# A change to a kernel

A Trainium2 kernel in Tile. Each change is traced through the code before it is run; then its result is given, and at the end why.

## The inputs

From the reference program:

~~~python
D_MODEL = 1024
BATCH = 1
SEQ = 512
DEPTH = 1
N_MIXERS = 4
QBLOCK = 128
NORM_EPS = 1e-6
NEG_BIG = -1e30
F32 = jnp.float32
DA_HEADS = 8
DA_HEAD_DIM = 64
DA_IN_WIDTH = 3 * DA_HEADS * 2 * DA_HEAD_DIM
NSA_HEADS = 16
NSA_KV_GROUPS = 2
NSA_HEAD_DIM = 64
NSA_QBLOCK = 64
CMP_BLOCK = 32
CMP_STRIDE = 16
CMP_HIDDEN = 256
SEL_BLOCK = 64
N_SELECT = 8
WINDOW = 512
NSA_IN_WIDTH = NSA_HEADS * NSA_HEAD_DIM + 6 * NSA_KV_GROUPS * NSA_HEAD_DIM + 3 * NSA_HEADS
GDN_HEADS = 8
GDN_HEAD_DIM = 128
GDN_CHUNK = 64
GDN_IN_WIDTH = 4 * GDN_HEADS * GDN_HEAD_DIM + 2 * GDN_HEADS
CONV_WIDTH = 4
LRU_WIDTH = D_MODEL
LRU_BLOCKS = 4
LRU_C = 8.0
N_GROUPS = 4
EXPERTS_PER_GROUP = 4
N_EXPERTS = N_GROUPS * EXPERTS_PER_GROUP
TOP_K_IN_GROUP = 2
D_EXPERT = 512
CTX_LEN = 256
GRID_W = 64
F_WIDTH = D_MODEL // 2
F_GROUPS = 4
F_GROUP_DIM = F_WIDTH // F_GROUPS
HEAD_DIM = 64
NA_WIDTH = D_MODEL - F_WIDTH
NA_HEADS = NA_WIDTH // HEAD_DIM
MIX_WIDTH = F_WIDTH + NA_WIDTH
WIN_ROWS_MAX = 8
def setup_inputs(seed=0):
    out = dict(first_inputs(seed))
    for name, value in second_inputs(seed + 1).items():
        if name != "x":
            out[name + "_2"] = value
    return out
def setup_inputs(seed=0):
    import zlib
    import numpy as np
    out = dict(_drawn_inputs(seed))
    spreads = {}
    factors = {'norm_ffn': 2.993,
     'da_q_norm': 4.668,
     'da_k_norm': 3.983,
     'da_lambda_q1': 2.874,
     'da_lambda_k2': 7.724,
     'da_subln': 3.412,
     'moe_b_group': 4.564,
     'moe_b_router': 8.0,
     'ctx_2': 2.855,
     'norm_g_2': 7.559,
     'b_ada_2': 3.702,
     'q_norm_g_2': 8.0,
     'k_norm_g_2': 8.0,
     'rel_bias_2': 40.174}
    for name, (base, spread) in spreads.items():
        noise = np.random.default_rng([zlib.crc32(name.encode()), seed]).standard_normal(out[name].shape)
        drawn = base * np.exp(spread * noise) if base else spread * noise
        out[name] = jnp.asarray(drawn.astype(out[name].dtype))
    for name, factor in factors.items():
        out[name] = (out[name] * factor).astype(out[name].dtype)
    return out
~~~

## The kernel

This version passes the check below. Parts that the changes do not touch are left out, as marked.

~~~python
import math
from contextlib import ExitStack
import numpy as np
import concourse.bass as bass
import concourse.tile as tile
from concourse import mybir
from concourse._compat import with_exitstack
F16 = mybir.dt.float16
F32 = mybir.dt.float32
I32 = mybir.dt.int32
AF = mybir.ActivationFunctionType
ALU = mybir.AluOpType
AX = mybir.AxisListType
PSUM = bass.MemoryType.PSUM
DRAM = bass.MemoryType.DRAM
P = 128
T = 512
D = 1024
NT = 4
KD = 8
EPS = 1e-6
NEG = -1e30
SW = 256.0
NE = 16
CAP = 96
NHALF = 257
def _table(items):
    t, n = {}, 0
    for name, w in items:
        t[name] = (n, n + w)
        n += w
    return t, n
COLS, NSMALL = _table((("qg", 1), ("kg", 1), ("subln", 1), ("g2", 8), ("cx", 8), ("cc", 8),
                       ("bada", 24), ("lam", 256), ("rb", 20), ("wr", 160), ("gffn", 8)))
CC, NCST = _table((("ident", 128), ("tri", 128), ("iota", CAP), ("lt4", 16), ("rc", 20), ("e96", NE), ("sel", 2),
                   ("hs", 8), ("gqs", 8), ("gks", 8)))
MASTER0 = 256.0
def _consts():
    c = np.zeros((P, NCST), np.float32)
    def put(name, a):
        c[:, CC[name][0]:CC[name][1]] = np.broadcast_to(np.asarray(a, np.float32), (P, CC[name][1] - CC[name][0]))
# ... lines 42 to 50 left out
        cs = np.clip(qc - 8, 0, 48)
# ... lines 52 to 57 left out
    put("rc", np.concatenate([3.0 - np.arange(4), np.tile(1.0 - np.arange(4), 4)]))
# ... lines 59 to 68 left out
    cs = np.concatenate([np.cos(ang), -np.sin(ang[:, :256])], 1)
    cs = cs.reshape(2, P, 513).transpose(1, 0, 2).reshape(P, 1026)
# ... lines 71 to 77 left out
def _window(rel):
    q = np.arange(P)
    k = np.arange(256)
    dr = k[None, :] % 8 - q[:, None] % 8 + 7
    dc = np.clip(k[None, :] // 8 - 8 - q[:, None] // 8, -15, 15) + 15
    return rel[:, dr, dc].transpose(1, 0, 2).reshape(P, 8 * 256)
@with_exitstack
def block_kernel(ctx: ExitStack, tc: tile.TileContext, a, out, dbg=None):
    nc = tc.nc
    const = ctx.enter_context(tc.tile_pool(name="const", bufs=1))
    big = ctx.enter_context(tc.tile_pool(name="big", bufs=1))
    wk = ctx.enter_context(tc.tile_pool(name="wk", bufs=1))
    tiny = ctx.enter_context(tc.tile_pool(name="tiny", bufs=3))
    psm = ctx.enter_context(tc.tile_pool(name="psm", bufs=3, space=PSUM))
    pst = ctx.enter_context(tc.tile_pool(name="pst", bufs=2, space=PSUM))
    pss = ctx.enter_context(tc.tile_pool(name="pss", bufs=3, space=PSUM))
    dram = ctx.enter_context(tc.tile_pool(name="dram", bufs=1, space=DRAM))
    def bank(kind, name):
        return {"mm": psm, "tp": pst, "sc": pss}[kind].tile([P, 512], F32, tag=kind, name=name)
    def slot(name, dt=F32):
        t = big.tile([P, 2048], F32, tag="slot", bufs=18, name=name)
        return t if dt == F32 else t.bitcast(dt)
    class View:
        def __init__(self, parts):
            self.parts, self.n = parts, parts[0].shape[1]
        def __getitem__(self, idx):
            k = idx[1]
            if isinstance(k, slice):
                assert (k.stop - 1) // self.n == k.start // self.n
                i = k.start // self.n
                return self.parts[i][(idx[0], slice(k.start - i * self.n, k.stop - i * self.n)) + idx[2:]]
            return self.parts[k // self.n][(idx[0], k % self.n) + idx[2:]]
    def rows(name, n=NT):
        return View([slot(f"{name}{i}").rearrange("p (t d) -> p t d", t=2) for i in range(n // 2)])
    def hl_slots(name):
        ts = [slot(f"{name}{i}", F16).rearrange("p (v k t) -> p v k t", v=2, k=4) for i in range(2)]
        return ts, View([t[:, 0] for t in ts]), View([t[:, 1] for t in ts])
    def w4(name, dt=F32):
        t = wk.tile([P, D], F32, tag="w4", bufs=5, name=name)
        return t if dt == F32 else t.bitcast(dt)
    def w2(name):
        return wk.tile([P, 512], F32, tag="w2", bufs=6, name=name)
    def sqt(name):
        return wk.tile([P, 512], F32, tag="sq", bufs=2, name=name)
    def h15(name):
        return wk.tile([P, 768], F16, tag="h15", bufs=5, name=name)
    def mm(o, lhsT, rhs, start, stop):
        nc.tensor.matmul(o, lhsT=lhsT, rhs=rhs, start=start, stop=stop)
    def mm3(o, lh, ll, rh, rl, first, last):
        mm(o, lh, rh, first, False)
        mm(o, lh, rl, False, False)
        mm(o, ll, rh, False, last)
    def stt(o, in0, sc, in1, op0=ALU.mult, op1=ALU.add):
        return nc.vector.scalar_tensor_tensor(o, in0, sc, in1, op0=op0, op1=op1)
    def hilo(h, l, src, scale=1.0):
        nc.scalar.activation(h, src, AF.Copy, scale=scale)
        if isinstance(scale, float) and scale == 1.0:
            return nc.vector.tensor_tensor(l, src, h, op=ALU.subtract)
        return stt(l, src, scale, h, op1=ALU.subtract)
    x_in = rows("x_in")
    cst = const.tile([P, NCST], F32, name="cst")
    gmixB = w4("gmixB")
    sm = const.tile([P, NSMALL], F32, name="sm")
    def S(name, i=0, n=1):
        lo = COLS[name][0]
        return sm[:, lo + i:lo + i + n]
    def K(name, i=0, n=None):
        lo, hi = CC[name]
        return cst[:, lo + i:(hi if n is None else lo + i + n)]
    ident = K("ident")
    mhalf = const.tile([P, 8], F32, name="mhalf")
    nc.gpsimd.memset(mhalf, -0.5)
    def load(src, name, parts=1, q=None, between=()):
        n = 2048 // src.shape[2]
        ts = [slot(f"{name}{i}") for i in range(-(-src.shape[1] // n))]
        step = max(n // parts, 1)
        for i in range(0, src.shape[1], step):
            w = min(step, src.shape[1] - i)
            o = ts[i // n][:, i % n * src.shape[2]:(i % n + w) * src.shape[2]].rearrange("p (k n) -> p k n", k=w)
            (q or nc.sync).dma_start(o, src[:, i:i + w])
            if i // step < len(between):
                between[i // step]()
        return ts
    def cols(w, c):
        return w[:, c * 512:(c + 1) * 512].rearrange("(k p) n -> p k n", p=P)
    def rsqrt(ss, n, mult, eps, name):
        u = tiny.tile([P, n], F32, tag=f"rs{n}", name=name + "u")
        nc.vector.tensor_scalar(u, ss, mult, eps, op0=ALU.mult, op1=ALU.add)
        r = tiny.tile([P, n], F32, tag=f"rr{n}", name=name + "r")
        nc.gpsimd.tensor_tensor(r, u, mhalf[:, :n], op=ALU.pow)
        return r
    def row_squares(src, name):
        ss = tiny.tile([P, 1], F32, tag="ss", name=name + "ss")
        junk = sqt(name + "j").bitcast(F16)
        nc.scalar.activation(junk, src, AF.Square, accum_out=ss)
        return ss
    def row_rstd(src, name, scale=1.0):
        ss = row_squares(src, name)
        return rsqrt(ss, 1, 1.0 / (D * scale * scale), EPS / (scale * scale), name)
    def transpose_to(o, in_, n=P):
        nc.tensor.transpose(o, in_, ident[:n, :n])
    def flip_half(src, h, l, t, nm, scale, g):
        pt = bank("tp", f"{nm}{t}{g}")
        for k in range(4):
            transpose_to(pt[:, k * P:(k + 1) * P], src[:, (g * 4 + k) * P:(g * 4 + k + 1) * P])
        o = (slice(None), slice(g * 4, g * 4 + 4), slice(t * P, (t + 1) * P))
        hilo(h[o], l[o], pt.rearrange("p (k t) -> p k t", k=4), scale)
    def flip_rows(src, h, l, t, nm, scale):
        for g in range(2):
            flip_half(src, h, l, t, nm, scale, g)
    class Fill:
        def __init__(self, gen, total):
            self.gen, self.total, self.done, self.live = gen, total, 0, True
        def step(self, n=1):
            for _ in range(n):
                if self.live:
                    try:
                        next(self.gen)
                        self.done += 1
                    except StopIteration:
                        self.live = False
        def upto(self, frac):
            while self.live and self.done < frac * self.total:
                self.step()
        def drain(self):
            while self.live:
                self.step()
    def run_all(*gens):
        for g in gens:
            for _ in g:
                pass
    class Weights:
        def __init__(self, src, name, scale=SW, parts=1, q=None, between=(), pool=()):
            self.r = load(src, name, parts, q, between)
            self.s = []
            self.name, self.scale, self.pool, self.i = name, scale, pool, 0
            self.pieces = 2 * len(self.r)
        def piece(self, n=1):
            for _ in range(n):
                if self.i == self.pieces:
                    return
                f, c = self.i // 2, slice(self.i % 2 * 1024, self.i % 2 * 1024 + 1024)
                if len(self.s) == f:
                    self.s.append(slot(f"{self.name}s{f}", F16).rearrange("p (v n) -> p v n", v=2))
                h, l, r = self.s[f][:, 0, c], self.s[f][:, 1, c], self.r[f][:, c]
                if self.i in self.pool:
                    nc.scalar.activation(r, r, AF.Copy, scale=self.scale)
                    nc.scalar.activation(h, r, AF.Copy)
                    nc.gpsimd.tensor_tensor(l, r, h, op=ALU.subtract)
                else:
                    hilo(h, l, r, self.scale)
                self.i += 1
        @property
        def w(self):
            self.piece(self.pieces)
            return [View([t[:, v].rearrange("p (k n) -> p k n", n=512) for t in self.s]) for v in range(2)]
    DQ = 1.0 / (64.0 * SW)
    def heads_norm(ps, o, name, desc):
        sq = sqt(name + "sq")
        nc.scalar.activation(sq, ps, AF.Square)
        ss = tiny.tile([P, 8], F32, tag="ss8", name=name + "ss8")
        nc.vector.reduce_sum(ss, sq.rearrange("p (h d) -> p h d", d=64), axis=AX.X)
        r = rsqrt(ss, 8, 1.0 / 64, EPS / (desc * desc), name)
        return lambda: nc.vector.tensor_tensor(o.rearrange("p (h d) -> p h d", d=64), ps.rearrange("p (h d) -> p h d", d=64),
                                               r[:, :, None].to_broadcast([P, 8, 64]), op=ALU.mult)
    def pairs_T(nats, gain, th, tl, name):
        n = len(nats) * P
        for j in range(4):
            pt = bank("tp", f"{name}p{j}")
            for t, nat in enumerate(nats):
                transpose_to(pt[:, t * P:(t + 1) * P], nat[:, j * P:(j + 1) * P])
            hilo(th[:, j, :n], tl[:, j, :n], pt[:, :n], gain(j))
            yield
    def project(ah, al, t, w, name, kk=range(KD), every=KD, dense=False, then=()):
        ps = bank("sc" if dense and (t + dense) % 2 == 0 else "mm", name)
        s = slice(t * P, (t + 1) * P)
        for i, k in enumerate(kk):
            mm3(ps, ah[:, k, s], al[:, k, s], w[0][:, k, :], w[1][:, k, :], k == kk[0], k == kk[-1])
            if i % every == every - 1 and k != kk[-1]:
                yield
                while then:
                    then.pop()()
        return ps
    def turn(norm, nat, s, o, row=None):
        def go():
            norm()
            if row is not None:
                v = nat.rearrange("p (h d) -> p h d", d=64)
                nc.vector.tensor_tensor(v, v, row[:, None, :].to_broadcast([P, 8, 64]), op=ALU.mult)
            hilo(s[:, :512], s[:, 512:], nat, 64.0 if row is None else 1.0)
            nc.sync.dma_start_transpose(o, s)
        return go
    def proj_heads(ah, al, n, w, gain, th, tl, desc, nm, nxt, every, late, done=None, dense=False, pop=1, turned=None, row=None):
        nats = []
        scale = []
# ... lines 273 to 291 left out
    def proj_plain(ah, al, n, w, evac, nm, nxt, every, late, dense=False):
        for t in range(n):
            ps = yield from project(ah, al, t, w.w, f"{nm}{t}", every=every, dense=dense)
            if t == 0 and late:
                yield from late.pop()
            evac(t, ps)
            if nxt:
                nxt.piece(-(-4 // n))
            yield
    _, hTh, hTl = hl_slots("hT")
    W = {}
    start = ExitStack()
    start.enter_context(tc.manual_schedule())
    def load_x(t):
        nc.sync.dma_start(x_in[:, t, :], a["x"][t * P:(t + 1) * P, :])
# ... lines 307 to 314 left out
    def x_scale(t):
        rs0[t] = row_rstd(x_in[:, t, :], f"n{t}")
    def x_norm(t):
        stt(x_in[:, t, :], x_in[:, t, :], rs0[t], gmixB, op1=ALU.mult)
    def x_flip(t, g):
        flip_half(x_in[:, t, :], hTh, hTl, t, "hp", 64.0, g)
    def q0_part(t, p):
        if p == 0:
            q0ps[t] = bank("sc" if t == 3 else "mm", f"q0{t}")
        w = W["q0"].s[p // 2].rearrange("p v (k n) -> p v k n", n=512)
        ts = slice(t * P, (t + 1) * P)
        for k in (2 * p, 2 * p + 1):
            mm3(q0ps[t], hTh[:, k, ts], hTl[:, k, ts], w[:, 0, k % 4, :], w[:, 1, k % 4, :], k == 0, k == KD - 1)
    def x_half(t):
        x_flip(t, 0)
        x_flip(t, 1)
# ... lines 331 to 359 left out
    lp = const.tile([P, 2], F32, name="lp")
# ... lines 361 to 364 left out
    csil = const.tile([P, KD, 32], F32, name="csil")
# ... lines 366 to 368 left out
    le = const.tile([P, 2], F32, name="le")
    nc.scalar.activation(le, lp, AF.Exp)
    lam = const.tile([P, 1], F32, name="lam")
    lt = const.tile([P, 1], F32, name="lt")
    nc.vector.tensor_sub(lt, le[:, 0:1], le[:, 1:2])
    nc.vector.tensor_scalar(lam, lt, 0.2, -1.0, op0=ALU.add, op1=ALU.mult)
    gq = const.tile([P, 8], F32, name="gq")
    gk = const.tile([P, 8], F32, name="gk")
# ... lines 377 to 380 left out
    wog = const.tile([P, 1], F32, name="wog")
    nc.vector.tensor_scalar_mul(wog, S("subln"), 0.8 * SW)
    tri = const.tile([P, P], F16, name="tri")
    nc.vector.tensor_copy(tri, K("tri"))
    ones = const.tile([P, P], F16, name="ones")
    nc.gpsimd.memset(ones, 1.0)
    misc = const.tile([P, 1152], F32, tag="misc", name="misc_a")
# ... lines 388 to 393 left out
    QK = [None, None]
# ... lines 395 to 408 left out
        def evac(t, ps):
            hilo(vh[:, t, :], vl[:, t, :], ps, 1.0 / SW)
        yield from proj_plain(hTh, hTl, NT, W[f"v{hf}"], evac, f"v{hf}", nxt, every, late, not hf)
    def qkslot(hf):
        QK[hf] = [slot(f"{x}k{hf}", F16).rearrange("p (v j t) -> p v j t", v=2, j=4) for x in "qk"]
    def attention(hf, fill, last=None):
        qh, ql, kh, kl = (x[:, v] for x in QK[hf] for v in range(2))
        vh, vl = vx[hf][:, 0], vx[hf][:, 1]
        steps = [(h, i) for h in range(4) for i in range(NT)]
# ... lines 418 to 420 left out
        def scores(h, i):
            n = P * (i + 1)
            nm = f"{hf * 4 + h}{i}"
            pscs = [bank("sc", f"s{nm}{c}") for c in range(2)]
            for step in range(3):
                for c in range(2):
                    r = slice(c * 64, c * 64 + 64)
                    A = (qh, qh, ql)[step]
                    B = (kh, kl, kh)[step]
                    mm(pscs[c][:, :n], A[r, h, i * P:(i + 1) * P], B[r, h, :n], step == 0, step == 2)
            st[h, i] = pscs
        def soft1(h, i):
# ... lines 433 to 436 left out
            if i == 0:
                sums_h[h] = tiny.tile([P, 2, 4], F32, tag="sums", name="sums" + nm)
            sums = sums_h[h]
            pex = []
            for c, ps in enumerate(st[h, i]):
                z = w2(f"z{nm}{c}")
                mx = tiny.tile([P, 1], F32, tag="mx", name=f"mx{nm}{c}")
# ... lines 444 to 448 left out
        def soft2(h, i):
            n = P * (i + 1)
            nm = f"{hf * 4 + h}{i}"
            pex, sums = st[h, i], sums_h[h]
            rho = tiny.tile([P, 1], F32, tag="rho", name="rho" + nm)
            nc.vector.reciprocal(rho, sums[:, 1, i:i + 1])
            nc.vector.tensor_scalar(rho, rho, sums[:, 0, i:i + 1], lam, op0=ALU.mult, op1=ALU.mult)
            stt(pex[0][:, :n], pex[1][:, :n], rho, pex[0][:, :n])
            st[h, i] = pex[0]
        def flip(h, i):
            n = P * (i + 1)
            nm = f"{hf * 4 + h}{i}"
            pd = st[h, i]
            pt = bank("tp", "pt" + nm)
            for b in range(i + 1):
                transpose_to(pt[:, b * P:(b + 1) * P], pd[:, b * P:(b + 1) * P])
            pth, ptl = h15("pth" + nm), h15("ptl" + nm)
            hilo(pth[:, :n], ptl[:, :n], pt[:, :n], 256.0)
            st[h, i] = (pth, ptl)
        def values(h, i):
            if i == 0:
                pos[h] = bank("mm", f"o{hf * 4 + h}")
            pth, ptl = st.pop((h, i))
            hs = slice(h * P, (h + 1) * P)
            for b in range(i + 1):
                bs = slice(b * P, (b + 1) * P)
                mm3(pos[h][:, i * P:(i + 1) * P], pth[:, bs], ptl[:, bs], vh[:, b, hs], vl[:, b, hs], b == 0, b == i)
        def norm_o(h):
# ... lines 477 to 480 left out
            ss = tiny.tile([P, 4], F32, tag="oss", name=f"oss{head}")
            nc.vector.reduce_sum(ss, sq.rearrange("p (h d) -> p h d", d=P), axis=AX.X)
            ep = tiny.tile([P, 4], F32, tag="oep", name=f"oep{head}")
# ... lines 484 to 488 left out
        def scale_o(h):
            head = hf * 4 + h
            po, r = pos[h]
            on = w2(f"on{head}")
            nc.vector.tensor_tensor(on.rearrange("p (h d) -> p h d", d=P), po.rearrange("p (h d) -> p h d", d=P),
                                    r[:, :, None].to_broadcast([P, 4, P]), op=ALU.mult)
            pos[h] = on
        def flip_o(h):
            head = hf * 4 + h
            on = pos.pop(h)
            pt = bank("tp", f"ot{head}")
            for i in range(NT):
                transpose_to(pt[:, i * P:(i + 1) * P], on[:, i * P:(i + 1) * P])
            hilo(oTh[:, head, :].rearrange("p (c r) -> p c r", r=8), oTl[:, head, :].rearrange("p (c r) -> p c r", r=8),
                 pt.rearrange("p (r c) -> p c r", r=8))
# ... lines 504 to 526 left out
    mod = const.tile([P, 24, 2], F32, name="mod")
    aff = const.tile([P, 2, KD], F32, name="aff")
# ... lines 529 to 531 left out
        ps = bank("sc", f"adap{n}")
# ... lines 533 to 545 left out
    def modulated():
        ada = {n: modulation(n) for n in range(4)}
        order = (2, 3, 0, 1)
        for n in order[:2]:
            next(ada[n])
        for i in range(4):
            yield from ada[order[i]]
            if i + 2 < 4:
                next(ada[order[i + 2]])
            if i == 3:
                for v in range(2):
                    stt(aff[:, v, :], mod[:, 8:16, v], 1.0, S("g2", 0, 8), op0=ALU.add, op1=ALU.mult)
# ... lines 558 to 564 left out
    def both():
        for i, _ in enumerate(proj_qkv(1, 2, None)):
            if i % 4 == 0:
                side.step()
            yield
# ... lines 570 to 572 left out
    XP = rows("XP")
    yps = {}
    def out_part(t, c, half, kk):
        if kk[0] == 0:
            yps[t, c] = bank("sc" if half and c else "mm", f"y{half}{t}{c}")
        s = slice(t * P, (t + 1) * P)
        wh, wl = ws[half].w
        for k in kk:
            mm3(yps[t, c], oTh[:, half * 4 + k, s], oTl[:, half * 4 + k, s], wh[:, 2 * k + c, :], wl[:, 2 * k + c, :], k == 0, k == 3)
    def out_add(t, c):
        cs = slice(c * 512, (c + 1) * 512)
        stt(XP[:, t, cs], yps[t, c], 1.0 / (64.0 * SW), XP[:, t, cs])
    def out_rows(t, c, half):
        out_part(t, c, half, [0, 1])
        if half == 0:
            yield
        out_part(t, c, half, [2, 3])
        out_add(t, c)
        yield
    def spread(col, o, nm):
        for c in range(2):
            ps = bank("mm", f"{nm}{c}")
            for q in range(4):
                mm(ps[:, q * P:(q + 1) * P], col(c * 4 + q).to_broadcast([P, P]), ident, True, True)
            nc.scalar.activation(o[:, c * 512:(c + 1) * 512], ps, AF.Copy)
            yield
    def wout(i):
        return Weights(a["da_w_out"][i * 512:(i + 1) * 512].rearrange("(k p) n -> p k n", p=P), f"wo{i}", wog)
    EW = []
    POOLED = {(0, 0): range(4), (0, 1): (0, 1), (0, 2): (3,)}
    def ahead(limit, q=None):
        while len(EW) < 3 * NE and sum(w.i < w.pieces for w in EW) < limit:
            e, j = divmod(len(EW), 3)
            nm = ("w_gate", "w_up", "w_down")[j]
            EW.append(Weights(a[nm][e].rearrange("(k p) n -> p k n", p=P), f"{nm}{e}", q=q, pool=POOLED.get((e, j), ())))
    def behind():
        xp = a["x"].rearrange("(r c) d -> c r d", r=8)
        for t in range(NT):
            nc.sync.dma_start(XP[:, t, :], xp[16 * t:16 * t + 16])
        ws.append(wout(1))
        for i in range(8):
            yield from out_rows(i // 2, i % 2, 0)
            if i >= 4:
                ws[1].piece(1)
    ws.append(wout(0))
    ws[0].piece(4)
    def split(i, n=1):
        for i in range(i, i + n):
            EW[i // 4].piece()
    def early(i):
        if i == 0:
            ahead(3)
        split((0, 2, 4)[i], (2, 2, 1)[i])
        if i < 2:
            out_part(i, 0, 1, [0, 1, 2])
            out_part(i, 1, 1, [0, 1, 2])
        else:
            out_part(2, 1, 1, [0, 1, 2])
    def behind1():
        for i, _ in enumerate(behind()):
            if i % 1 == 0:
                side.step()
            yield
        side.drain()
    attention(1, Fill(behind1(), 16), early)
    gates = {n: View([t.rearrange("p (k n) -> p k n", k=4) for t in load(cols(a["w_ada"], n), f"ada{n}")]) for n in (4, 5)}
    gp, gr, gm = {}, {}, {}
    def gates_mm(n):
        gp[n] = bank("sc", f"adap{n}")
        for k in range(KD):
            j = k % 4
            mm(gp[n][32 * j:32 * j + 32, :], csil[:, k, :], gates[n][:, k, :], k < 4, k >= 4)
    def gates_rows(n):
        gr[n] = sqt(f"ar{n}")
        nc.scalar.activation(gr[n], gp[n], AF.Copy)
    def gates_cols(n):
        gm[n] = bank("sc", f"modp{n}")
        for q in range(4):
            mm(gm[n][:, q * 2:q * 2 + 2], gr[n][:, q * P:(q + 1) * P], K("sel"), True, True)
    def gates_add(n):
        nc.vector.tensor_tensor(mod[:, n * 4:n * 4 + 4, :], gm[n][:, :8].rearrange("p (n v) -> p n v", v=2),
                                S("bada", n * 4, 4)[:, :, None].to_broadcast([P, 4, 2]), op=ALU.add)
    gainB = w4("gainB")
    nc.gpsimd.dma_start(gainB, a["norm_ffn"].partition_broadcast(P))
    XSh = const.tile([P, NT * D], F16, tag="late", name="XSh").rearrange("p (t d) -> p t d", t=NT)
    XS = [[XSh[:, t, :], w2(f"XSl{t}").bitcast(F16)] for t in range(NT)]
    y_d = dram.tile([NE * CAP, D], F32, name="y_d")
    x1_d = dram.tile([T, D], F32, name="x1_d")
    gx_d = dram.tile([1, D], F32, name="gx_d")
    x2_d = dram.tile([T, D], F32, name="x2_d")
    lgp = bank("mm", "lgp")
    xTs = {}
    rs = {}
    def row_norm(t):
        nc.scalar.dma_start(x1_d[t * P:(t + 1) * P, :], XP[:, t, :])
        rs[t] = row_rstd(XP[:, t, :], f"m{t}", 64.0)
    xg = {}
    def gained(t):
        xg[t] = w4(f"xs{t}")
        nc.vector.tensor_tensor(xg[t], XP[:, t, :], gainB, op=ALU.mult)
    def split_rows(t):
        nc.scalar.activation(XS[t][0], xg[t], AF.Copy, scale=rs[t])
        stt(XS[t][1], xg[t], rs[t], XS[t][0], op1=ALU.subtract)
    def scaled_rows(t):
        xs = w4(f"xs{t}")
        stt(xs, XP[:, t, :], rs[t], gainB, op1=ALU.mult)
        nc.scalar.activation(XS[t][0], xs, AF.Copy)
        nc.gpsimd.tensor_tensor(XS[t][1], xs, XS[t][0], op=ALU.subtract)
    def flip_x(t, g):
        if g == 0:
            xTs[t] = w4(f"xT{t}").rearrange("p (k t) -> p k t", k=KD)
        pt = bank("tp", f"xTp{t}{g}")
        for k in range(4):
            transpose_to(pt[:, k * P:(k + 1) * P], XP[:, t, (g * 4 + k) * P:(g * 4 + k + 1) * P])
        o, i = xTs[t][:, g * 4:g * 4 + 4, :], pt.rearrange("p (k t) -> p k t", k=4)
        if g == 0:
            nc.scalar.activation(o, i, AF.Copy)
        else:
            nc.vector.tensor_copy(o, i)
    lgq = {}
    def last_logits():
        lgq[0] = bank("sc", "lgq")
        return lgq[0][:, :20]
    def logits(t):
        o = lgp[:, t * 20:(t + 1) * 20] if t < NT - 1 else last_logits()
        for k in range(KD):
            mm(o, xTs[t][:, k, :], wrg[:, k, :], k == 0, k == KD - 1)
    route = ExitStack()
    route.enter_context(tc.manual_schedule())
    def out_rest(t, c):
        out_part(t, c, 1, [3] if t < 2 or (t, c) == (2, 1) else range(4))
        out_add(t, c)
    if dbg == "x1":
        for t in range(NT):
            out_rest(t, 0)
            out_rest(t, 1)
            nc.sync.dma_start(out[t * P:(t + 1) * P, :], XP[:, t, :])
        return
    mk = const.tile([P, 1152], F32, tag="misc", name="misc_m")
    off = [0]
    def t3(shape, dt=F32):
        n = int(np.prod(shape))
        v = mk[:, off[0]:off[0] + n]
        off[0] += n
        if dt != F32:
            v = v.bitcast(dt)[:, :n]
        if len(shape) > 1:
            names = "abcd"[:len(shape)]
            v = v.rearrange(f"p ({' '.join(names)}) -> p {' '.join(names)}", **{c: s for c, s in zip(names, shape)})
        return v
    lg = t3([4, 20])
    def biased(t):
        stt(lg[:, t, :], lgp[:, t * 20:(t + 1) * 20] if t < NT - 1 else lgq[0][:, :20], rs[t], S("rb", 0, 20))
    R = t3([4, 5, 4])
    A16 = t3([4, NE], F16)
# ... lines 728 to 731 left out
    def best(o, t, r, op):
        stt(o.rearrange("p (b e) -> p b e", b=4), R[:, t, 1:], r, R[:, t, 0][:, :, None].to_broadcast([P, 4, 4]), op0=op, op1=ALU.is_gt)
    def ranks(lo, hi):
        n = slice(lo * 5, hi * 5)
        w = (hi - lo) * 5
        v = lg[:, lo:hi].rearrange("p t (b e) -> p (t b) e", e=4)
        g = ge[:, n]
        nc.vector.tensor_tensor(g, v[:, :, None, :].to_broadcast([P, w, 4, 4]), v[:, :, :, None].to_broadcast([P, w, 4, 4]),
                                op=ALU.is_ge)
        nc.vector.tensor_tensor(g, g, K("lt4").rearrange("p (e f) -> p e f", e=4)[:, None].to_broadcast([P, w, 4, 4]), op=ALU.mult)
        nc.vector.tensor_tensor(df[:, n, :, :4], g, g.rearrange("p n e f -> p n f e"), op=ALU.subtract)
        nc.vector.reduce_sum(R[:, lo:hi].rearrange("p t b e -> p (t b) e"), df[:, n], axis=AX.X)
        for t in range(lo, hi):
            best(A16[:, t], t, 0.0, ALU.is_lt)
    out_rest(0, 0)
    out_rest(0, 1)
    row_norm(0)
    out_rest(1, 0)
    out_rest(1, 1)
    out_rest(2, 1)
    flip_x(0, 0)
    flip_x(0, 1)
    row_norm(1)
    out_rest(2, 0)
    scaled_rows(0)
    logits(0)
    flip_x(1, 0)
# ... lines 759 to 762 left out
    scaled_rows(1)
    logits(1)
    biased(0)
    flip_x(2, 0)
    flip_x(2, 1)
    out_part(3, 1, 1, range(4))
    scaled_rows(2)
    biased(1)
    out_add(3, 1)
    row_norm(3)
    gained(3)
    logits(2)
    flip_x(3, 0)
    flip_x(3, 1)
    biased(2)
    ranks(0, 3)
    gates_mm(4)
    logits(3)
    gates_mm(5)
    split_rows(3)
    gates_rows(4)
    biased(3)
    ranks(3, 4)
    ahead(5)
    pk = bank("sc", "pk")
    for t in range(NT):
        if t == NT - 1:
            gates_rows(5)
            gates_cols(4)
            gates_cols(5)
        o = pk[:, t * NE:(t + 1) * NE]
        mm(o, tri, A16[:, t, :], True, t == 0)
        for u in range(t):
            mm(o, ones, A16[:, u, :], False, u == t - 1)
    for t in range(NT):
        mm(pk[:, 64:64 + NE], ones, A16[:, t, :], t == 0, t == NT - 1)
    rkp = pk[:, :64].rearrange("p (t e) -> p t e", t=4)
    rkm = t3([4, NE])
    stt(rkm, A16, -4096.0, rkp)
    SE = {}
    def chosen(se, rank):
        nc.vector.tensor_tensor(se, rank.to_broadcast([P, 4, CAP]), K("iota")[:, None, :].to_broadcast([P, 4, CAP]),
                                op=ALU.is_equal)
    def slots_of(e):
        SE[e] = h15(f"se{e}")[:, :4 * CAP].rearrange("p (t c) -> p t c", t=4)
        chosen(SE[e], rkm[:, :, e:e + 1])
    def picked(pt, se, g):
        for k in range(4):
            ds_ = slice((g * 4 + k) * P, (g * 4 + k + 1) * P)
            for t in range(NT):
                for v in range(2):
                    mm(pt[:, k * CAP:(k + 1) * CAP], XS[t][v][:, ds_], se[:, t, :], t + v == 0, t + v == NT)
    DG = 1.0 / (64.0 * SW)
    HS = 16.0
    W4 = 4 * CAP
    xgs, ht, psg = {}, {}, {}
    def pick(e):
        h, l = h15(f"xgh{e}"), h15(f"xgl{e}")
        for g in range(2):
            pt = bank("tp", f"xgp{e}{g}")
            picked(pt, SE[e], g)
            last = hilo(h[:, g * W4:(g + 1) * W4], l[:, g * W4:(g + 1) * W4], pt[:, :W4])
        xgs[e] = [v.rearrange("p (k t) -> p k t", k=KD) for v in (h, l)]
        return last
    def hidden(e, j, nxt):
        wh, wl = EW[3 * e + j].w
        h, l = xgs[e]
        ps = bank("mm", f"gu{j}_{e}")
        for m in range(4):
            ms = slice(m * P, (m + 1) * P)
            o = ps[:, m * CAP:(m + 1) * CAP]
            for k in range(KD):
                mm(o, wh[:, k, ms], h[:, k, :], k == 0, False)
                mm(o, wh[:, k, ms], l[:, k, :], False, False)
                mm(o, wl[:, k, ms], h[:, k, :], False, k == KD - 1)
            if nxt:
                nxt.piece()
        psg[e, j] = ps
    def silu(e):
        sg = w2(f"sg{e}")
        nc.scalar.activation(sg[:, :W4], psg[e, 0][:, :W4], AF.Silu, scale=DG)
        ht[e] = sg
    def gated(e):
        sg = ht[e]
        stt(sg[:, :W4], psg[e, 1][:, :W4], DG * HS, sg[:, :W4], op1=ALU.mult)
        hx = h15(f"hx{e}")
        hilo(hx[:, :W4], hx[:, W4:], sg[:, :W4])
        ht[e] = hx
    def down(e, nxt):
        hh, hl = ht[e][:, :W4], ht[e][:, W4:]
        wh, wl = EW[3 * e + 2].w
        y = w4(f"y{e}")
        for c in range(2):
            ps = bank("sc", f"yp{e}{c}")
            for f in range(4):
                fs = slice(f * CAP, (f + 1) * CAP)
                mm3(ps[:CAP, :], hh[:, fs], hl[:, fs], wh[:, 2 * f + c, :], wl[:, 2 * f + c, :], f == 0, f == 3)
            if nxt:
                nxt.piece(2)
            cs = slice(c * 512, (c + 1) * 512)
            nc.scalar.activation(y[:CAP, cs], ps[:CAP, :], AF.Copy, scale=1.0 / (HS * SW))
        nc.gpsimd.dma_start(y_d[e * CAP:(e + 1) * CAP, :], y[:CAP, :])
    slots_of(0)
    split(6, 2)
    routed = pick(0)
    split(8, 4)
    route.close()
    rest = ExitStack()
    rest.enter_context(tc.issue_after(routed.ins))
    slots_of(1)
    gates_add(4)
    gates_add(5)
    lgg = lg[:, :, 0:4]
    mg = t3([4])
    nc.vector.reduce_max(mg, lgg, axis=AX.X)
    OH = t3([2, 4, NE])
# ... lines 879 to 885 left out
    ex = t3([4, 4])
    nc.vector.tensor_tensor(ex, lgg, mg[:, :, None].to_broadcast([P, 4, 4]), op=ALU.subtract)
    nc.scalar.activation(ex, ex, AF.Exp)
    gate = t3([4])
# ... lines 890 to 895 left out
    den = t3([4])
    nc.vector.tensor_scalar(den, dl, 1.0, None, op0=ALU.add)
    nc.vector.reciprocal(den, den)
    nc.vector.tensor_tensor(wt[:, 0, :], den, gate, op=ALU.mult)
# ... lines 900 to 911 left out
    posi = t3([2, 4], I32)
    stt(posi, rsel, CAP - 1.0, esel, op0=ALU.min)
    wmain = t3([2, 4])
    stt(wmain, rsel, float(CAP), wt, op0=ALU.is_lt, op1=ALU.mult)
    rest.close()
    for e in range(NE - 2):
        hidden(e, 0, EW[3 * e + 1])
# ... lines 919 to 923 left out
        if e > 0:
            down(e - 1, nxt)
        else:
            nxt.piece(4)
        ahead(5)
        hidden(e, 1, EW[3 * e + 2])
        ahead(5)
        gated(e)
    tail = ExitStack()
    tail.enter_context(tc.manual_schedule())
    e = NE - 2
    hidden(e, 0, EW[3 * e + 1])
# ... lines 936 to 951 left out
    XP = rows("XQ")
# ... lines 953 to 964 left out
    with tc.If(most > CAP):
# ... lines 966 to 970 left out
        y2_d = dram.tile([CAP, D], F32, name="y2_d")
# ... lines 972 to 1019 left out
    def fetch(t):
        for j in range(2):
            nc.gpsimd.indirect_dma_start(out=yg[j][:, t, :], out_offset=None, in_=y_d[:, :],
                                         in_offset=bass.IndirectOffsetOnAxis(ap=posi[:, j, t:t + 1], axis=0))
    def combined(t):
        for j in range(2):
            stt(XP[:, t, :], yg[j][:, t, :], wmain[:, j, t:t + 1], XP[:, t, :])
# ... lines 1027 to 1034 left out
    cnT = const.tile([P, 4096], F16, tag="late", name="cnT")
    cnh, cnl = (cnT[:, i * 2048:(i + 1) * 2048].rearrange("p (k t) -> p k t", k=KD) for i in range(2))
    def context_cols(k):
        pt = bank("tp", f"cnp{k}")
        for t in range(2):
            transpose_to(pt[:, t * P:(t + 1) * P], crow[t][:, k * P:(k + 1) * P])
        u = sqt(f"cnu{k}")[:, :256]
        nc.scalar.activation(u, pt[:, :256], AF.Identity, scale=aff[:, 1, k:k + 1], bias=mod[:, k, 1:2])
        hilo(cnh[:, k, :], cnl[:, k, :], u, 16.0)
# ... lines 1044 to 1049 left out
    def row_scale(t):
        rr[t] = row_rstd(XP[:, t, :], f"xn{t}")
        nc.scalar.dma_start(x2_d[t * P:(t + 1) * P, :], XP[:, t, :])
    def row_affine(t):
        x = w4(f"xr{t}")
        stt(x, XP[:, t, :], rr[t], AB[0], op1=ALU.mult)
        nc.vector.tensor_tensor(x, x, AB[1], op=ALU.add)
        xr[t] = x
    def row_flip(t):
        flip_rows(xr[t], xh, xl, t, "xnp", 16.0)
    def evac_vc(t, ps):
        hilo(vch[:, t, :], vcl[:, t, :], ps, 1.0 / SW)
    late = []
    cps = {}
    def project_c(nm, t, kk=range(KD)):
        if kk[0] == 0:
            cps[nm, t] = bank("sc" if nm == "vc" else "mm", f"{nm}{t}")
        w = W[nm[0]].w
        s = slice(t * P, (t + 1) * P)
        for k in kk:
            mm3(cps[nm, t], cnh[:, k, s], cnl[:, k, s], w[0][:, k, :], w[1][:, k, :], k == 0, k == KD - 1)
    def load_bias(j):
        nb = lc[:, 1024:1536]
        nc.gpsimd.dma_start(nb, a["nbias"][:, j * 512:(j + 1) * 512])
        nc.gpsimd.tensor_scalar(nb, nb, 2048.0, None, op0=ALU.mult)
# ... lines 1075 to 1117 left out
    maskb = const.tile([P, 1152], F32, tag="misc", name="misc_b")
    mask = maskb[:, :768]
    nc.sync.dma_start(mask, a["mask"])
    lc = const.tile([P, 2048], F32, tag="late", name="late_b")
# ... lines 1122 to 1126 left out
    gxc = const.tile([P, KD], F32, name="gxc")
# ... lines 1128 to 1143 left out
        ps = bank("sc" if i % 2 else "mm", f"vx{b}")
# ... lines 1145 to 1155 left out
        ps = bank("sc" if t % 2 else "mm", f"ng{t}")
# ... lines 1157 to 1161 left out
    cT, cTh, cTl = hl_slots("cT")
    dfg = lc[:, 1536:1792].bitcast(F16).rearrange("p (v n) -> p v n", v=2)
    yT = slot("yT", F16).rearrange("p (v g t) -> p v g t", v=2, g=4)
    SC = 1.0 / 65536.0
    def fourier():
# ... lines 1167 to 1220 left out
        nys = const.tile([1, 257], F16, name="nys")
# ... lines 1222 to 1248 left out
        def fouriered(t):
            s = slice(t * P, (t + 1) * P)
            ps = bank("mm", f"fo{t}")
            for g in range(4):
                mm3(ps, yT[:, 0, g, s], yT[:, 1, g, s], f4.w[0][:, g, :], f4.w[1][:, g, :], g == 0, g == 3)
            yield
            fg = fos[t]
            stt(fg[:, 512:], ps, D2, fg[:, :512], op1=ALU.mult)
            src = fg[:, :512].bitcast(F16)
            hilo(src[:, :512], src[:, 512:], fg[:, 512:], 4.0)
            nc.sync.dma_start_transpose(cT[0].rearrange("p v k t -> p (v k) t")[:, :, s], src)
            yield
# ... lines 1261 to 1272 left out
    ISC = 1.0 / 2048.0
    KEYS = [[(0, 448, 64), (64, 0, 192)], [(0, 64, 256)], [(0, 192, 256)], [(0, 320, 192), (192, 0, 64)]]
    VB = [[0, 1], [1, 2], [2, 3], [3, 0]]
    def neighbours(fill):
        steps = [(j, t) for j in range(4) for t in range(NT)]
        st, pos = {}, {}
        ring = [slot(f"ring{i}", F16).rearrange("p (v c n) -> p v c n", v=2, c=2) for i in range(2)]
        def scores(j, t):
            pscs = [bank("sc", f"ns{t}{j}{c}") for c in range(2)]
            for (o, s0, n), (bh, bl) in [(x, (kxh, kxl)) for x in KEYS[t]] + [((256, 0, 256), (kch, kcl))]:
                for step in range(3):
                    for c in range(2):
                        r = slice(c * 64, c * 64 + 64)
                        A = (qxh, qxh, qxl)[step]
                        B = (bh, bl, bh)[step]
                        mm(pscs[c][:, o:o + n], A[r, j, t * P:(t + 1) * P], B[r, j, s0:s0 + n], step == 0, step == 2)
            st[j, t] = pscs
        def soft(j, t):
            if t == 0:
                if j > 0:
                    load_bias(j)
                pos[j, "b"] = lc[:, 1024:1536]
                pos[j, "s"] = tiny.tile([P, 8], F32, tag="nsum", name=f"nsum{j}")
            sums = pos[j, "s"]
            zs = []
            for c in range(2):
                nm = f"n{j}{t}{c}"
                m = nbm[c]
                if t != 2:
                    v = (0, 1, 1, 2)[t] * 256
                    nc.gpsimd.tensor_tensor(m[:, :256], pos[j, "b"][:, c * 256:(c + 1) * 256], mask[:, v:v + 256], op=ALU.add)
                z = w2("z" + nm)
                mx = tiny.tile([P, 1], F32, tag="mx", name="mx" + nm)
                nc.vector.tensor_tensor_reduce(out=z, in0=st[j, t][c], in1=m, scale=-ISC, scalar=3e38, op0=ALU.add,
                                               op1=ALU.min, accum_out=mx)
                nc.scalar.activation(z, z, AF.Exp, bias=mx, scale=-1.0, accum_out=sums[:, 2 * t + c:2 * t + c + 1])
                nc.scalar.activation(ring[t % 2][:, 0, c, :512], z, AF.Copy, scale=256.0)
                zs.append(z)
            st[j, t] = zs
        def flip(j, t):
            for c in range(2):
                src = ring[t % 2][:, 0, c]
                stt(src[:, 512:], st[j, t][c], 256.0, src[:, :512], op1=ALU.subtract)
                nc.sync.dma_start_transpose(ring[t % 2][:, 1, c].rearrange("p (b q) -> p b q", q=P), src)
        def values(j, t):
            if t == 0:
                pos[j] = bank("mm", f"na{j}")
            for c in range(2):
                pth, ptl = (ring[t % 2][:, 1, c, v * 512:(v + 1) * 512] for v in range(2))
                hs = slice((2 * j + c) * 64, (2 * j + c + 1) * 64)
                os_ = slice((2 * t + c) * 64, (2 * t + c + 1) * 64)
                for b in range(4):
                    bs = slice(b * P, (b + 1) * P)
                    vh, vl, vb = (vxh, vxl, VB[t][b]) if b < 2 else (vch, vcl, b - 2)
                    mm3(pos[j][:, os_], pth[:, bs], ptl[:, bs], vh[:, vb, hs], vl[:, vb, hs], b == 0, b == 3)
        def gated_o(j):
            rc = tiny.tile([P, 8], F32, tag="nrc", name=f"nrc{j}")
            nc.vector.reciprocal(rc, pos[j, "s"])
            nc.vector.tensor_scalar(rc, rc, 1.0 / 4096.0, None, op0=ALU.mult)
            on = sqt(f"non{j}")
            nc.vector.tensor_tensor(on.rearrange("p (h d) -> p h d", d=64), pos[j].rearrange("p (h d) -> p h d", d=64),
                                    rc[:, :, None].to_broadcast([P, 8, 64]), op=ALU.mult)
            nc.vector.tensor_tensor(on.rearrange("p (t d) -> p t d", t=4), on.rearrange("p (t d) -> p t d", t=4),
                                    ng[:, :, j * P:(j + 1) * P], op=ALU.mult)
            pos[j] = on
        def flip_o(j):
            pt = bank("tp", f"nT{j}")
            for t in range(NT):
                transpose_to(pt[:, t * P:(t + 1) * P], pos[j][:, t * P:(t + 1) * P])
            hilo(cTh[:, 4 + j, :], cTl[:, 4 + j, :], pt, 4.0)
        n = len(steps)
        for s in range(n + 5):
            if s < n:
                scores(*steps[s])
            fill.upto((s + 0.4) / (n + 1))
            if 2 <= s < n + 2:
                values(*steps[s - 2])
            if s < n:
                soft(*steps[s])
            if s >= 3 and (s - 3) % 4 == 3 and s - 3 < n:
                gated_o(steps[s - 3][0])
            fill.upto((s + 0.8) / (n + 1))
            if s < n:
                flip(*steps[s])
            if s >= 4 and (s - 4) % 4 == 3 and s - 4 < n:
                flip_o(steps[s - 4][0])
        fill.drain()
    neighbours(Fill(fourier(), 72))
    gB = w4("gB")
    nc.gpsimd.dma_start(gB, gx_d[0, :].partition_broadcast(P))
    W["o1"] = Weights(cols(a["w_out"], 1), "bo1")
    XP = rows("XR")
    for t in range(NT):
        nc.sync.dma_start(XP[:, t, :], x2_d[t * P:(t + 1) * P, :])
    ow = [W["o0"].w, W["o1"].w]
    op = out.rearrange("(r c) d -> c r d", r=8)
    for t in range(NT):
        s = slice(t * P, (t + 1) * P)
        for c in range(2):
            ps = bank("mm", f"z{t}{c}")
            o = w2(f"out{t}{c}")
            end = (t, c) == (NT - 1, 1)
            for i, w in ((0, 384), (384, 128)) if end else ((0, 512),):
                ns = slice(i, i + w)
                if i:
                    ps = bank("sc", "zlast")
                for k in range(KD):
                    mm3(ps[:, ns], cTh[:, k, s], cTl[:, k, s], ow[c][0][:, k, ns], ow[c][1][:, k, ns], k == 0, k == KD - 1)
                cs = slice(c * 512 + i, c * 512 + i + w)
                nc.vector.tensor_tensor(o[:, ns], ps[:, ns], gB[:, cs], op=ALU.mult)
                nc.vector.tensor_tensor(XP[:, t, cs], XP[:, t, cs], o[:, ns], op=ALU.add)
                if end:
                    nc.sync.dma_start(op[16 * t:16 * t + 16, :, cs], XP[:, t, cs])
            if t == NT - 1 and c == 0:
                nc.sync.dma_start(op[16 * t:16 * t + 16, :, :512], XP[:, t, :512])
        if t < NT - 1:
            nc.sync.dma_start(op[16 * t:16 * t + 16], XP[:, t, :])
def host_arrays(i):
    f = lambda n: np.asarray(i[n])
    rep = lambda v: np.broadcast_to(np.asarray(v).reshape(1, -1), (P, np.size(v)))
    colT = lambda v: np.asarray(v).reshape(-1, P).T
    parts = {
        "qg": np.tile(f("da_q_norm")[0], 2)[:, None],
        "kg": np.tile(f("da_k_norm")[0], 2)[:, None],
        "subln": f("da_subln")[0][:, None],
        "g2": colT(f("norm_g_2")[0]),
        "cx": colT(f("c_2")[0]),
        "cc": colT(f("c_ctx_2")),
        "bada": colT(f("b_ada_2")[0]),
        "lam": rep(np.concatenate([f("da_lambda_q1")[0], f("da_lambda_k1")[0], f("da_lambda_q2")[0], f("da_lambda_k2")[0]])),
        "rb": rep(np.concatenate([f("moe_b_group")[0], f("moe_b_router")[0]])),
        "wr": np.concatenate([f("moe_w_group")[0], f("moe_w_router")[0]], 1).reshape(KD, P, 20).transpose(1, 0, 2).reshape(P, 160),
        "gffn": colT(f("norm_ffn")[0]),
    }
    return {
        "x": f("x")[0], "small": np.concatenate([parts[n] for n in COLS], 1), **_consts(),
        "da_w_in": f("da_w_in")[0], "da_w_out": f("da_w_out")[0], "norm_mix": f("norm_mix")[0], "norm_ffn": f("norm_ffn")[0],
        "w_gate": f("moe_w_gate")[0], "w_up": f("moe_w_up")[0], "w_down": f("moe_w_down")[0],
        "w_ada": f("w_ada_2")[0], "w_in": f("w_in_2")[0], "w_four": f("w_four_2")[0], "w_out": f("w_out_2")[0],
        "ctx": f("ctx_2")[0], "g2rows": np.ascontiguousarray(rep(np.concatenate([f("q_norm_g_2")[0], f("k_norm_g_2")[0]]))), "nbias": _window(f("rel_bias_2")[0]),
    }
def kernel(**inputs):
# ... lines 1415 to 1419 left out
    for n, v in arrays.items():
        aps[n[3:]] = nc.dram_tensor(n, v.shape, mybir.dt.from_np(v.dtype), kind="ExternalInput").ap()
    out = nc.dram_tensor("out", (T, D), F32, kind="ExternalOutput").ap()
# ... lines 1423 to 1427 left out
~~~

## The check

Each version is built for the chip and then run in the instruction-level simulator with its race detector on. The run must end, and the outputs must be finite and agree with the reference within bounds. A version can fail by a data race, a semaphore race, a deadlock, NaN or inf, wrong values, a read of memory that it has not written, or a refusal by the build. The simulator fills memory that was never written with NaN and refuses most reads of bytes that still belong to an earlier tile. Tile gives a tile its slot at its first write; tiles of one tag take their slots in the order in which the code first writes them, while other ready work may be reordered; a deadlock over slots is found when the kernel is built.

## Change 1, to the kernel above

~~~diff
--- before.py
+++ after.py
@@ -670,14 +670,18 @@
     def gained(t):
         xg[t] = w4(f"xs{t}")
         nc.vector.tensor_tensor(xg[t], XP[:, t, :], gainB, op=ALU.mult)
-    def split_rows(t):
+    def high_rows(t):
         nc.scalar.activation(XS[t][0], xg[t], AF.Copy, scale=rs[t])
+    def low_rows(t):
         stt(XS[t][1], xg[t], rs[t], XS[t][0], op1=ALU.subtract)
     def scaled_rows(t):
-        xs = w4(f"xs{t}")
-        stt(xs, XP[:, t, :], rs[t], gainB, op1=ALU.mult)
-        nc.scalar.activation(XS[t][0], xs, AF.Copy)
-        nc.gpsimd.tensor_tensor(XS[t][1], xs, XS[t][0], op=ALU.subtract)
+        xg[t] = w4(f"xs{t}")
+        stt(xg[t], XP[:, t, :], rs[t], gainB, op1=ALU.mult)
+        if t < 2:
+            halves(t)
+    def halves(t):
+        nc.scalar.activation(XS[t][0], xg[t], AF.Copy)
+        (nc.gpsimd if t == 2 else nc.vector).tensor_tensor(XS[t][1], xg[t], XS[t][0], op=ALU.subtract)
     def flip_x(t, g):
         if g == 0:
             xTs[t] = w4(f"xT{t}").rearrange("p (k t) -> p k t", k=KD)
@@ -743,9 +747,11 @@
         nc.vector.reduce_sum(R[:, lo:hi].rearrange("p t b e -> p (t b) e"), df[:, n], axis=AX.X)
         for t in range(lo, hi):
             best(A16[:, t], t, 0.0, ALU.is_lt)
+    gates_mm(4)
     out_rest(0, 0)
     out_rest(0, 1)
     row_norm(0)
+    gates_rows(4)
     out_rest(1, 0)
     out_rest(1, 1)
     out_rest(2, 1)
@@ -769,27 +775,23 @@
     scaled_rows(2)
     biased(1)
     out_add(3, 1)
+    gained(3)
     row_norm(3)
-    gained(3)
     logits(2)
     flip_x(3, 0)
     flip_x(3, 1)
+    halves(2)
     biased(2)
     ranks(0, 3)
-    gates_mm(4)
     logits(3)
+    gates_cols(4)
     gates_mm(5)
-    split_rows(3)
-    gates_rows(4)
+    high_rows(3)
     biased(3)
     ranks(3, 4)
     ahead(5)
     pk = bank("sc", "pk")
     for t in range(NT):
-        if t == NT - 1:
-            gates_rows(5)
-            gates_cols(4)
-            gates_cols(5)
         o = pk[:, t * NE:(t + 1) * NE]
         mm(o, tri, A16[:, t, :], True, t == 0)
         for u in range(t):
@@ -807,9 +809,9 @@
         SE[e] = h15(f"se{e}")[:, :4 * CAP].rearrange("p (t c) -> p t c", t=4)
         chosen(SE[e], rkm[:, :, e:e + 1])
     def picked(pt, se, g):
-        for k in range(4):
-            ds_ = slice((g * 4 + k) * P, (g * 4 + k + 1) * P)
-            for t in range(NT):
+        for t in range(NT):
+            for k in range(4):
+                ds_ = slice((g * 4 + k) * P, (g * 4 + k + 1) * P)
                 for v in range(2):
                     mm(pt[:, k * CAP:(k + 1) * CAP], XS[t][v][:, ds_], se[:, t, :], t + v == 0, t + v == NT)
     DG = 1.0 / (64.0 * SW)
@@ -863,8 +865,11 @@
             nc.scalar.activation(y[:CAP, cs], ps[:CAP, :], AF.Copy, scale=1.0 / (HS * SW))
         nc.gpsimd.dma_start(y_d[e * CAP:(e + 1) * CAP, :], y[:CAP, :])
     slots_of(0)
+    low_rows(3)
+    gates_rows(5)
     split(6, 2)
     routed = pick(0)
+    gates_cols(5)
     split(8, 4)
     route.close()
     rest = ExitStack()
@@ -1342,51 +1347,80 @@
             hilo(cTh[:, 4 + j, :], cTl[:, 4 + j, :], pt, 4.0)
         n = len(steps)
         for s in range(n + 5):
+            if s == n - 1:
+                break
             if s < n:
                 scores(*steps[s])
-            fill.upto((s + 0.4) / (n + 1))
+            fill.upto((s + 0.4) / (n - 0.5))
             if 2 <= s < n + 2:
                 values(*steps[s - 2])
             if s < n:
                 soft(*steps[s])
             if s >= 3 and (s - 3) % 4 == 3 and s - 3 < n:
                 gated_o(steps[s - 3][0])
-            fill.upto((s + 0.8) / (n + 1))
+            fill.upto((s + 0.8) / (n - 0.5))
             if s < n:
                 flip(*steps[s])
             if s >= 4 and (s - 4) % 4 == 3 and s - 4 < n:
                 flip_o(steps[s - 4][0])
         fill.drain()
+        W["o1"] = Weights(cols(a["w_out"], 1), "bo1")
+        begin()
+        scores(*steps[n - 1])
+        values(*steps[n - 3])
+        soft(*steps[n - 1])
+        flip(*steps[n - 1])
+        XR.append(rows("XR"))
+        for t in range(NT):
+            nc.sync.dma_start(XR[0][:, t, :], x2_d[t * P:(t + 1) * P, :])
+        z_part(0, 0, range(4))
+        W["o1"].piece(1)
+        values(*steps[n - 2])
+        z_part(1, 0, range(4))
+        flip_o(2)
+        z_part(2, 0, range(4))
+        W["o1"].piece(1)
+        values(*steps[n - 1])
+        gated_o(3)
+        W["o1"].piece(2)
+        z_part(3, 0, range(4))
+        flip_o(3)
+        z_part(0, 1, range(4))
+    zs, XR = {}, []
+    zone = ExitStack()
+    def begin():
+        nc.gpsimd.dma_start(gB, gx_d[0, :].partition_broadcast(P))
+        zone.enter_context(tc.manual_schedule())
+    def z_part(t, c, kk, ns=slice(0, 512)):
+        if kk[0] == 0:
+            zs[t, c] = bank("sc" if c == 0 and t < 3 else "mm", f"z{t}{c}")
+        s = slice(t * P, (t + 1) * P)
+        ow = W[f"o{c}"].w
+        for k in kk:
+            mm3(zs[t, c][:, ns], cTh[:, k, s], cTl[:, k, s], ow[0][:, k, ns], ow[1][:, k, ns], k == 0, k == KD - 1)
+    op = out.rearrange("(r c) d -> c r d", r=8)
+    def z_rows(t, c, ns=slice(0, 512)):
+        o = w2(f"out{t}{c}")
+        cs = slice(c * 512 + ns.start, c * 512 + ns.stop)
+        nc.vector.tensor_tensor(o[:, ns], zs[t, c][:, ns], gB[:, cs], op=ALU.mult)
+        nc.vector.tensor_tensor(XR[0][:, t, cs], XR[0][:, t, cs], o[:, ns], op=ALU.add)
+        nc.sync.dma_start(op[16 * t:16 * t + 16, :, cs], XR[0][:, t, cs])
+    gB = w4("gB")
     neighbours(Fill(fourier(), 72))
-    gB = w4("gB")
-    nc.gpsimd.dma_start(gB, gx_d[0, :].partition_broadcast(P))
-    W["o1"] = Weights(cols(a["w_out"], 1), "bo1")
-    XP = rows("XR")
     for t in range(NT):
-        nc.sync.dma_start(XP[:, t, :], x2_d[t * P:(t + 1) * P, :])
-    ow = [W["o0"].w, W["o1"].w]
-    op = out.rearrange("(r c) d -> c r d", r=8)
-    for t in range(NT):
-        s = slice(t * P, (t + 1) * P)
-        for c in range(2):
-            ps = bank("mm", f"z{t}{c}")
-            o = w2(f"out{t}{c}")
-            end = (t, c) == (NT - 1, 1)
-            for i, w in ((0, 384), (384, 128)) if end else ((0, 512),):
-                ns = slice(i, i + w)
-                if i:
-                    ps = bank("sc", "zlast")
-                for k in range(KD):
-                    mm3(ps[:, ns], cTh[:, k, s], cTl[:, k, s], ow[c][0][:, k, ns], ow[c][1][:, k, ns], k == 0, k == KD - 1)
-                cs = slice(c * 512 + i, c * 512 + i + w)
-                nc.vector.tensor_tensor(o[:, ns], ps[:, ns], gB[:, cs], op=ALU.mult)
-                nc.vector.tensor_tensor(XP[:, t, cs], XP[:, t, cs], o[:, ns], op=ALU.add)
-                if end:
-                    nc.sync.dma_start(op[16 * t:16 * t + 16, :, cs], XP[:, t, cs])
-            if t == NT - 1 and c == 0:
-                nc.sync.dma_start(op[16 * t:16 * t + 16, :, :512], XP[:, t, :512])
-        if t < NT - 1:
-            nc.sync.dma_start(op[16 * t:16 * t + 16], XP[:, t, :])
+        z_part(t, 0, range(4, KD))
+        z_rows(t, 0)
+    z_part(0, 1, range(4, KD))
+    z_rows(0, 1)
+    for t in range(1, NT - 1):
+        z_part(t, 1, range(KD))
+        z_rows(t, 1)
+    t = NT - 1
+    for i, w in ((0, 384), (384, 128)):
+        zs.pop((t, 1), None)
+        z_part(t, 1, range(KD), slice(i, i + w))
+        z_rows(t, 1, slice(i, i + w))
+    zone.close()
 def host_arrays(i):
     f = lambda n: np.asarray(i[n])
     rep = lambda v: np.broadcast_to(np.asarray(v).reshape(1, -1), (P, np.size(v)))
~~~

### Trace

1. Hunks in diff order.
 - `split_rows` splits into `high_rows`/`low_rows`. `scaled_rows` stores `xg[t]` and calls `halves` only for t < 2. The low half moves to `nc.vector` except at t = 2. (SBUF tags w4, w2, late.)
 - `gates_mm(4)` moves to the head of the route, before `out_rest(0, 0)`. `gates_rows(4)` goes after `row_norm(0)`. (PSUM tag "sc".)
 - `gained(3)` swaps with `row_norm(3)`. `halves(2)` and `gates_cols(4)` are placed. The gate calls leave the `pk` loop.
 - `picked` exchanges its k and t loops. (PSUM tag "tp".)
 - `low_rows(3)`, `gates_rows(5)` and `gates_cols(5)` move around `pick(0)`.
 - `neighbours` peels its last step, loads `o1` and XR early, and starts the z banks ("sc", "mm") in a manual zone.

2. Row splits. `xg[2]` is written by `scaled_rows(2)` and read by `halves(2)`, which comes later. `xg[3]` is written by `gained(3)`, while `rs[3]` comes from `row_norm(3)`; `high_rows(3)` and `low_rows(3)` follow both. The only readers of XS are in `picked`, reached by `pick(0)`, and `low_rows(3)` is written before it. The operands are SBUF tiles with the same shapes on VectorE, which is legal there. The w4 tag has 5 buffers. Around `flip_x(3, 0)` the live ones are xT2, xs2, xs3 and xT3, with gainB released after `gained(3)`. There is room.

3. Is there an "sc" bank for `gates_mm(4)` at its new place? The pool is `psm ... bufs=3`, `pst ... bufs=2`, `pss ... bufs=3`, so "sc" has exactly three banks. `out_part` chooses `bank("sc" if half and c else "mm", ...)`. The printed `early` does the following:
 - i = 0: `out_part(0, 0, 1, [0, 1, 2])` takes "mm", and `out_part(0, 1, 1, [0, 1, 2])` takes "sc" for y01.
 - i = 1: y10 takes "mm", y11 takes "sc".
 - i = 2: `out_part(2, 1, 1, [0, 1, 2])` takes "sc" for y21.

 The call to `early` lies in left-out lines of `attention`. It must happen before the route, because `out_rest` passes `[3]` for (0,0), (0,1), (1,0), (1,1) and (2,1), and without kk[0] == 0 it reads an existing `yps[t, c]`. At the route's start y01, y11 and y21 therefore hold all three "sc" banks, each with k = 0..2 accumulated and k = 3 missing.

4. What releases one of them? The last access of y01 is `out_add(0, 1)` in `out_rest(0, 1)`. That add reads the result of `out_part(0, 1, 1, [3])`, three TensorE matmuls. The same holds for y11 and y21 in `out_rest(1, 1)` and `out_rest(2, 1)`. All of these are written after the new `gates_mm(4)`.

 `gates_mm(4)` begins with `gp[n] = bank("sc", f"adap{n}")`, and its first write is a TensorE matmul. It sits after `route.enter_context(tc.manual_schedule())`, so issue order here is the written one. TensorE would have to issue adap4's first matmul, which needs a bank, before the k = 3 matmul of y01. The bank needs VectorE's `out_add(0, 1)`, and that add needs the later matmul. The Trainium skill's TensorE page says MATMULs start and complete in program order and that only LDWEIGHTS is pulled ahead, so the engine does not step over the blocked matmul either.

5. Did the earlier order have the same cycle? There the "sc" first writes ran y01, y11, y21, y31, adap4, lgq and so on. y31 is opened by `out_part(3, 1, 1, range(4))`, after `out_rest(0, 1)` had released y01. adap4 came after `ranks(0, 3)`, when y11 and y21 had also been added. No first write stood in front of its own release. The new order puts adap4 fourth, with no release before it. The cycle is adap4 bank → `out_add(0, 1)` → y01 k = 3 matmul → behind adap4 on TensorE. The escape would be a manual region that lets a blocked instruction be passed; no printed line shows this.

6. `picked` after the exchange. All four k ranges, 96 columns each, lie in one bank of `pt`, with start `t + v == 0`. First trip t = 0: k = 0, v = 0 starts and v = 1 adds; then k = 1, v = 0 starts in the same bank on all 128 partitions. The Trainium skill's PSUM page states that `first_mm` clears the written bits of the whole 2 KiB bank on the quadrants written, not only of the output columns. k = 2 and k = 3 clear again. At t = 1, k = 0, v = 0 has start False and finds its bits clear, so it overwrites the t = 0 sum. The same happens for k = 1 and k = 2; only k = 3 keeps t = 0. At t = 2 and t = 3 the bits are set and the adds are right. Expert inputs would thus lose the 128 tokens of row tile t = 0 in three of four column blocks per half. On a chip the values would stay finite and wrong, with no error. This is a second fault, met only in execution.

7. Gates otherwise. `gates_mm` starts at k = 0..3 on partitions 32*j, one quadrant each, so its starts do not clear one another. `gates_add(4)` and `gates_add(5)` come after `gates_cols(5)`, and the modp banks are written by then.

8. The end of `neighbours`. The main loop breaks at s = 15, after `gated_o(2)` at s = 14. The tail does scores(15), values(13), soft(15), flip(15), values(14), flip_o(2), values(15), gated_o(3), flip_o(3), so no step is lost. The first z parts use k = 0..3, which is `cT[0]`, written by the fourier generator that `fill.drain()` has finished. k = 4..7 follow `flip_o(3)`. z00, z10 and z20 use "sc"; the two banks of scores(15) are read by `soft(15)` before z10 needs one. z30 and z01 use "mm" beside na3. `gB`, `zs`, `begin`, `z_part` and `XR` are bound before the `neighbours` call. The "slot" total there depends on left-out lines and cannot be formed.

9. Ranking. The bank cycle of steps 3 to 5 is settled by the printed tag counts and written order, and a cycle over slots is found when the kernel is built. The overwritten sums of step 6 need a run and so rank second. The second fault would decide if the manual region did let later matmuls pass. The forecast is a deadlock over the three "sc" banks, with adap4 waiting for y01.

Verdict before the run: it deadlocks (chance of passing: 5 in 100).

### Result

The version deadlocked.

~~~text
DeadlockException: Deadlock detected!
Tile adap4_2810 (needed by I-2811, InstMatmult from kernel.py::125) is waiting for a slot of tag 'sc' of pool 'pss' (bufs=3); all of that tag's slots are held by y101_2724, y111_2753, y121_2767.
Tile w_up10_3052 (needed by I-3054, InstDMACopy from kernel.py::157) is waiting for a slot of tag 'slot' of pool 'big' (bufs=18); all of that tag's slots are held by XP0_1910, XP1_1911, ada40_2784, ada41_2785, ada50_2788, ada51_2789, oT1_740, w_down00_2703, w_down01_2704, w_gate0s0_2707, w_gate0s1_2736, w_gate10_3048, w_gate11_3049, w_up00_2699, w_up01_2700, w_up0s0_2763, wo1s0_2393, wo1s1_2608.
If the tiles on a line above must be live at the same time, raise bufs= for their tag or give some of them another tag.
  line 1457, in kernel: with tile.TileContext(nc) as tc:
~~~

## Trying a fix

Steps 3 to 5 found this fault: adap4_2810 is the first write of the moved `gates_mm(4)`, and y101_2724, y111_2753, y121_2767 are the three "sc" banks of `pss`. The rule for the written bits in step 6 holds too, so `picked` is mended as well. The "slot" line for w_up10 likely follows from the stopped route.

~~~diff
--- before.py
+++ after.py
@@ -748,7 +748,7 @@
         for t in range(lo, hi):
             best(A16[:, t], t, 0.0, ALU.is_lt)
-    gates_mm(4)
     out_rest(0, 0)
     out_rest(0, 1)
+    gates_mm(4)
     row_norm(0)
     gates_rows(4)
@@ -810,7 +810,7 @@
         chosen(SE[e], rkm[:, :, e:e + 1])
     def picked(pt, se, g):
-        for t in range(NT):
-            for k in range(4):
-                ds_ = slice((g * 4 + k) * P, (g * 4 + k + 1) * P)
+        for k in range(4):
+            ds_ = slice((g * 4 + k) * P, (g * 4 + k + 1) * P)
+            for t in range(NT):
                 for v in range(2):
                     mm(pt[:, k * CAP:(k + 1) * CAP], XS[t][v][:, ds_], se[:, t, :], t + v == 0, t + v == NT)
~~~

`out_add(0, 1)` now precedes adap4 and frees its bank. Later "sc" tiles of the route find three banks enough: y31, then lgq, modp4 and adap5, then pk after `biased(3)` and modp5 after `gates_rows(5)`. Each column block in `picked` closes its sum before the next start clears bits. ar4 holds one of two "sq" tiles, which leaves one for the row norms. The open risk is the "slot" total in the new tail, where `o1` and XR are loaded early beside tiles from left-out lines. Chance of passing: 77 in 100.

The patched version passed the check.

The run confirms that the place of `gates_mm(4)` made the deadlock and that the slots in the new tail suffice; the patched version was not run on a chip. The patch cures the fault. Restoring the loops in `picked` gives up that exchange, so its first column block again waits for `low_rows(3)`. One start per bank, at the first matmul only, and one stop, at the last matmul only, would keep it. No run tested the `picked` hunk alone, so its need rests on the rule for the written bits and not on a run.

## Why change 1 failed

The rule that decides is stated with the check: a tile takes its slot at its first write, and a cycle over slots stops the build. The manual region kept the written order on TensorE. Before the change `gates_mm(4)` stood after `ranks(0, 3)`, when `out_add` had already been written for every tile that `early` had opened.

For `picked`, the Trainium skill's PSUM page gives the rule: a start clears the written bits of the whole bank on the quadrants it writes, so sums open side by side in one bank on the same quadrants cannot each have a start of their own. The earlier loops finished one column block before starting the next.

On a chip. The build stops while the instructions are being ordered, so no program exists and nothing reaches a chip.

The trace in hindsight. The forecast of a deadlock was right, and steps 3 to 5 decided it. Step 3 rested on the left-out call of `early`; the holders in the message confirm it. Step 5's open escape, that "a blocked instruction be passed", did not occur.

Step 2 is false in "The only readers of XS are in `picked`": `low_rows` and `halves` also read `XS[t][0]`, after the line that writes it, so nothing follows from the slip.

Step 6 named a second fault that no run has shown, since the build stopped first and the patched version no longer has the exchanged loops. It rests on the rule for the written bits. Step 8's slot total still cannot be formed from the printed lines, but the patched version keeps the same end of `neighbours` and passes, so the slots suffice there.

To carry over. When a matmul that opens a PSUM tile is moved earlier in a manually scheduled region, list the tiles of its tag first written before the moved line, and count those whose last use is written after it. If they fill all `bufs` slots, at least one of those last uses must be able to finish without an instruction that stands behind the moved matmul on its engine.
